# Retimed positions of the mLSTM work items for the first two half-sequences in branch_m's weave

A Trainium2 kernel in Tile, reviewed for correctness before it was run.

## The reference

~~~python
import math
import jax, jax.numpy as jnp
from jax import lax
import numpy as np
D_MODEL = 1024
BATCH = 1
SEQ = 1024
DEPTH = 1
MEM_LEN = 256
M_HEADS = 4
M_DQK = 128
M_DV = 256
CHUNK = 128
CONV_K = 4
D_HEADS = 8
D_HD = 64
D_DV = 2 * D_HD
Q_BLOCK = 128
C_HEADS = 4
C_DQK = 128
C_DV = 256
D_FF = 4 * D_MODEL
N_BRANCH = 3
EPS = 1e-6
M_QK_W = M_HEADS * M_DQK
M_V_W = M_HEADS * M_DV
D_Q_W = D_HEADS * 2 * D_HD
D_V_W = D_HEADS * D_DV
C_Q_W = C_HEADS * C_DQK
C_V_W = C_HEADS * C_DV
IN_SPLIT_SIZES = (M_QK_W, M_QK_W, M_V_W, M_HEADS, M_HEADS, M_V_W, D_Q_W, D_Q_W, D_V_W, C_Q_W)
IN_COLS = sum(IN_SPLIT_SIZES)
kernel_name = 'hybrid_mlstm_diffattn_memxattn_block'
def rms_norm(x, g):
    xf = x.astype(jnp.float32)
    y = xf * lax.rsqrt(jnp.mean(xf * xf, axis=-1, keepdims=True) + EPS)
    return (y * g.astype(jnp.float32)).astype(x.dtype)
def lambda_init(layer):
    return 0.8 - 0.6 * math.exp(-0.3 * layer)
def causal_depthwise_conv(x, w, b):
    c = x.shape[-1]
    y = lax.conv_general_dilated(x, w.astype(x.dtype).reshape(CONV_K, 1, c), window_strides=(1,),
                                 padding=[(CONV_K - 1, 0)], dimension_numbers=('NWC', 'WIO', 'NWC'),
                                 feature_group_count=c)
    return y + b.astype(x.dtype)
def mlstm_chunkwise(q, k, v, ig, fg_pre):
    bsz, seq, nh, dk = q.shape
    dv = v.shape[-1]
    nc = seq // CHUNK
    f32 = jnp.float32
    def to_chunks(t):
        t = t.astype(f32).reshape(bsz, nc, CHUNK, nh, -1)
        return t.transpose(1, 0, 3, 2, 4)
    qc = to_chunks(q * (dk ** -0.5))
    kc = to_chunks(k)
    vc = to_chunks(v)
    igc = to_chunks(ig[..., None])[..., 0]
    lfc = to_chunks(jax.nn.log_sigmoid(fg_pre.astype(f32))[..., None])[..., 0]
    causal = jnp.tril(jnp.ones((CHUNK, CHUNK), dtype=bool))
    def step(carry, xs):
        C, n, m = carry
        qq, kk, vv, ii, lf = xs
        bcum = jnp.cumsum(lf, axis=-1)
        logd = bcum[..., :, None] - bcum[..., None, :] + ii[..., None, :]
        logd = jnp.where(causal, logd, -jnp.inf)
        inter = bcum + m[..., None]
        m_loc = jnp.maximum(inter, jnp.max(logd, axis=-1))
        w_intra = jnp.exp(logd - m_loc[..., None])
        w_inter = jnp.exp(inter - m_loc)
        s = jnp.einsum('bhjd,bhsd->bhjs', qq, kk) * w_intra
        num = jnp.einsum('bhjs,bhsv->bhjv', s, vv) + w_inter[..., None] * jnp.einsum('bhjd,bhdv->bhjv', qq, C)
        den = jnp.sum(s, axis=-1) + w_inter * jnp.einsum('bhjd,bhd->bhj', qq, n)
        h = num / jnp.maximum(jnp.abs(den), jnp.exp(-m_loc))[..., None]
        b_end = bcum[..., -1]
        log_w = b_end[..., None] - bcum + ii
        m_new = jnp.maximum(b_end + m, jnp.max(log_w, axis=-1))
        w_s = jnp.exp(log_w - m_new[..., None])
        decay = jnp.exp(b_end + m - m_new)
        C_new = decay[..., None, None] * C + jnp.einsum('bhs,bhsd,bhsv->bhdv', w_s, kk, vv)
        n_new = decay[..., None] * n + jnp.einsum('bhs,bhsd->bhd', w_s, kk)
        return (C_new, n_new, m_new), h
    init = (jnp.zeros((bsz, nh, dk, dv), f32), jnp.zeros((bsz, nh, dk), f32), jnp.zeros((bsz, nh), f32))
    _, hc = lax.scan(step, init, (qc, kc, vc, igc, lfc))
    return hc.transpose(1, 0, 3, 2, 4).reshape(bsz, seq, nh, dv)
def diff_attention(q, k, v, q_g, k_g, lam, subln_g, lam_init):
    q = rms_norm(q, q_g)
    k = rms_norm(k, k_g)
    bsz, seq, nh, _, d = q.shape
    nb = seq // Q_BLOCK
    qb = q.reshape(bsz, nb, Q_BLOCK, nh, 2, d).transpose(1, 0, 3, 4, 2, 5)
    kt = k.transpose(0, 2, 3, 1, 4)
    vt = v.transpose(0, 2, 1, 3)
    kpos = jnp.arange(seq)
    scale = d ** -0.5
    def block(args):
        qblk, i = args
        s = jnp.einsum('bhcqd,bhckd->bhcqk', qblk, kt).astype(jnp.float32) * scale
        qpos = i * Q_BLOCK + jnp.arange(Q_BLOCK)
        s = jnp.where(kpos[None, :] <= qpos[:, None], s, -jnp.inf)
        p = jax.nn.softmax(s, axis=-1)
        a = p[:, :, 0] - lam * p[:, :, 1]
        return jnp.einsum('bhqk,bhkv->bhqv', a.astype(vt.dtype), vt)
    o = lax.map(block, (qb, jnp.arange(nb)))
    o = o.transpose(1, 0, 3, 2, 4).reshape(bsz, seq, nh, -1)
    o = rms_norm(o, subln_g) * (1.0 - lam_init)
    return o.reshape(bsz, seq, -1)
def memory_cross_attention(q, mem, mem_g, w_kv, q_g, k_g):
    bsz, seq, _ = q.shape
    qh = rms_norm(q.reshape(bsz, seq, C_HEADS, C_DQK), q_g)
    mkv = rms_norm(mem, mem_g) @ w_kv
    mk, mv = jnp.split(mkv, [C_Q_W], axis=-1)
    mk = rms_norm(mk.reshape(bsz, -1, C_HEADS, C_DQK), k_g)
    mv = mv.reshape(bsz, -1, C_HEADS, C_DV)
    s = jnp.einsum('bshd,bmhd->bhsm', qh, mk).astype(jnp.float32) * (C_DQK ** -0.5)
    p = jax.nn.softmax(s, axis=-1)
    o = jnp.einsum('bhsm,bmhv->bshv', p.astype(mv.dtype), mv)
    return o.reshape(bsz, seq, -1)
def setup_inputs(seed: int = 0) -> dict:
    key = jax.random.key(seed)
    ks = iter(jax.random.split(key, 40))
    def nrm(shape, scale):
        return scale * jax.random.normal(next(ks), shape, jnp.float32)
    def gain(shape):
        return 1.0 + nrm(shape, 0.02)
    L = DEPTH
    return {
        'x': nrm((BATCH, SEQ, D_MODEL), 1.0),
        'mem': nrm((BATCH, MEM_LEN, D_MODEL), 1.0),
        'norm_mix_g': gain((L, D_MODEL)),
        'w_in': nrm((L, D_MODEL, IN_COLS), D_MODEL ** -0.5),
        'b_igate': nrm((L, M_HEADS), 0.1),
        'b_fgate': jnp.linspace(3.0, 6.0, M_HEADS, dtype=jnp.float32)[None, :] + nrm((L, M_HEADS), 0.1),
        'conv_w': nrm((L, CONV_K, 2 * M_QK_W), CONV_K ** -0.5),
        'conv_b': nrm((L, 2 * M_QK_W), 0.02),
        'm_norm_g': gain((L, M_V_W)),
        'dq_norm_g': gain((L, D_HD)),
        'dk_norm_g': gain((L, D_HD)),
        'lam_q1': nrm((L, D_HD), 0.1),
        'lam_k1': nrm((L, D_HD), 0.1),
        'lam_q2': nrm((L, D_HD), 0.1),
        'lam_k2': nrm((L, D_HD), 0.1),
        'subln_g': gain((L, D_DV)),
        'cq_norm_g': gain((L, C_DQK)),
        'ck_norm_g': gain((L, C_DQK)),
        'mem_norm_g': gain((L, D_MODEL)),
        'w_mem_kv': nrm((L, D_MODEL, C_Q_W + C_V_W), D_MODEL ** -0.5),
        'w_gate': nrm((L, D_MODEL, N_BRANCH * D_MODEL), D_MODEL ** -0.5),
        'b_gate': nrm((L, N_BRANCH * D_MODEL), 0.02),
        'w_proj_m': nrm((L, M_V_W, D_MODEL), M_V_W ** -0.5),
        'w_proj_d': nrm((L, D_V_W, D_MODEL), D_V_W ** -0.5),
        'w_proj_c': nrm((L, C_V_W, D_MODEL), C_V_W ** -0.5),
        'w_out': nrm((L, D_MODEL, D_MODEL), D_MODEL ** -0.5),
        'norm_mlp_g': gain((L, D_MODEL)),
        'w_up': nrm((L, D_MODEL, D_FF), D_MODEL ** -0.5),
        'w_down': nrm((L, D_FF, D_MODEL), D_FF ** -0.5),
    }
def reference(x, mem, norm_mix_g, w_in, b_igate, b_fgate, conv_w, conv_b, m_norm_g, dq_norm_g, dk_norm_g,
              lam_q1, lam_k1, lam_q2, lam_k2, subln_g, cq_norm_g, ck_norm_g, mem_norm_g, w_mem_kv,
              w_gate, b_gate, w_proj_m, w_proj_d, w_proj_c, w_out, norm_mlp_g, w_up, w_down):
    split_idx = np.cumsum(np.array(IN_SPLIT_SIZES))[:-1].tolist()
    bsz, seq, _ = x.shape
    for l in range(DEPTH):
        h = rms_norm(x, norm_mix_g[l])
        proj = h @ w_in[l]
        mq, mk, mv, mi, mf, mo, dq, dk, dv, cq = jnp.split(proj, split_idx, axis=-1)
        qk = jax.nn.silu(causal_depthwise_conv(jnp.concatenate([mq, mk], axis=-1), conv_w[l], conv_b[l]))
        mq, mk = jnp.split(qk, 2, axis=-1)
        hm = mlstm_chunkwise(mq.reshape(bsz, seq, M_HEADS, M_DQK), mk.reshape(bsz, seq, M_HEADS, M_DQK),
                             mv.reshape(bsz, seq, M_HEADS, M_DV), mi + b_igate[l], mf + b_fgate[l]).astype(x.dtype)
        y_m = jax.nn.sigmoid(mo) * rms_norm(hm, m_norm_g[l].reshape(M_HEADS, M_DV)).reshape(bsz, seq, M_V_W)
        lam_i = lambda_init(l)
        lam = (jnp.exp(jnp.sum(lam_q1[l].astype(jnp.float32) * lam_k1[l].astype(jnp.float32)))
               - jnp.exp(jnp.sum(lam_q2[l].astype(jnp.float32) * lam_k2[l].astype(jnp.float32))) + lam_i)
        y_d = diff_attention(dq.reshape(bsz, seq, D_HEADS, 2, D_HD), dk.reshape(bsz, seq, D_HEADS, 2, D_HD),
                             dv.reshape(bsz, seq, D_HEADS, D_DV), dq_norm_g[l], dk_norm_g[l], lam,
                             subln_g[l], lam_i)
        y_c = memory_cross_attention(cq, mem, mem_norm_g[l], w_mem_kv[l], cq_norm_g[l], ck_norm_g[l])
        g_m, g_d, g_c = jnp.split(jax.nn.sigmoid(h @ w_gate[l] + b_gate[l]), N_BRANCH, axis=-1)
        merged = g_m * (y_m @ w_proj_m[l]) + g_d * (y_d @ w_proj_d[l]) + g_c * (y_c @ w_proj_c[l])
        x = x + merged @ w_out[l]
        h2 = rms_norm(x, norm_mlp_g[l])
        x = x + jnp.square(jax.nn.relu(h2 @ w_up[l])) @ w_down[l]
    return x
_drawn_inputs = setup_inputs
def setup_inputs(seed=0):
    import zlib
    import numpy as np
    out = dict(_drawn_inputs(seed))
    spreads = {}
    factors = {'norm_mix_g': 2.979,
     'b_igate': 64.0,
     'conv_b': 61.391,
     'm_norm_g': 46.861,
     'dq_norm_g': 6.212,
     'dk_norm_g': 6.11,
     'lam_k2': 3.673,
     'subln_g': 34.201,
     'cq_norm_g': 8.0,
     'ck_norm_g': 8.0,
     'mem_norm_g': 8.0,
     'b_gate': 8.0,
     'norm_mlp_g': 8.98}
    for name, (base, spread) in spreads.items():
        noise = np.random.default_rng([zlib.crc32(name.encode()), seed]).standard_normal(out[name].shape)
        drawn = base * np.exp(spread * noise) if base else spread * noise
        out[name] = __import__('jax').numpy.asarray(drawn.astype(out[name].dtype))
    for name, factor in factors.items():
        out[name] = (out[name] * factor).astype(out[name].dtype)
    return out
~~~

## The kernel before

This version passed the check below.

Parts that the change does not touch are left out, as marked.

~~~python
import math
from contextlib import ExitStack, contextmanager
import numpy as np
import concourse.bass as bass
import concourse.tile as tile
from concourse import mybir
from concourse.masks import make_identity
F32 = mybir.dt.float32
F32R = mybir.dt.float32r
AF = mybir.ActivationFunctionType
ALU = mybir.AluOpType
AX = mybir.AxisListType
PSUM = bass.MemoryType.PSUM
P = 128
D = 1024
S = 1024
NT = 8
NK = 8
EPS = 1e-6
NEG = -1.0e30
LAM_INIT = 0.8 - 0.6 * math.exp(-0.3 * 0)
R_MIX, R_MEM, R_MLP, R_MN, R_CB, R_CW, R_BG = 0, 8, 16, 24, 32, 40, 72
R_SUB, R_CQ, R_CK, R_DQ, R_DK, R_END = 96, 97, 98, 99, 100, 101
NG = 9
def f32(ap):
    return ap.bitcast(F32)
class Banks:
    def __init__(self, enter, name):
        self.pools = [enter(name=f"{name}{i}", bufs=1, space=PSUM) for i in range(8)]
    def tile(self, shape, dt, tag, name):
        return self.pools[int(tag[-1])].tile(shape, dt, tag=tag, name=name)
class Ring:
    def __init__(self, pools):
        self.pools, self.i = pools, -1
    def tile(self, *a, **k):
        self.i += 1
        return self.pools[self.i % len(self.pools)].tile(*a, **k)
# ... lines 38 to 45 left out
class Layer:
# ... lines 47 to 63 left out
    def other_tile(self):
        return self.pmm.tile([P, 512], F32, tag=f"mm{1 - self.nmm}", name=self.name("pr"))
    def po_tile(self):
        return self.ptp.tile([P, 512], F32, tag="tp", name=self.name("po"))
# ... lines 68 to 88 left out
    def rings(self, *spec):
        with ExitStack() as c:
            yield [
                Ring([c.enter_context(self.tc.tile_pool(name=f"{n}{i}", bufs=1)) for i in range(k)]) for n, k in spec
# ... lines 93 to 97 left out
    def load_w(self, src, n, kper):
# ... lines 99 to 101 left out
        for k0 in range(0, nk, kper):
            raw = self.rp.tile([P, kper * n], F32, tag="raw", name=self.name("raw"))
            nc.sync.dma_start(raw.rearrange("p (k n) -> p k n", k=kper), src[:, k0 : k0 + kper, :])
            t = self.wp.tile([P, 2, kper * n], F32R, tag="w", name=self.name("w"))
# ... lines 106 to 109 left out
    def mm_tile(self, n=512):
        self.nmm = (self.nmm + 1) % self.kmm
        return self.pmm.tile([P, 512], F32, tag=f"mm{self.nmm}", name=self.name("mm"))[:, 0:n]
    def tp_tile(self):
        return self.ptp.tile([P, 512], F32, tag="tp", name=self.name("tp"))
    def sc_tile(self):
        return self.psc.tile([P, 1024], F32, tag="sc", name=self.name("sc"))
# ... lines 117 to 139 left out
    def consts(self, tmp):
        nc, cp, a = self.nc, self.cp, self.a
        self.ident = cp.tile([P, P], F32, name="ident")
        make_identity(nc, self.ident)
        self.mhalf = cp.tile([P, 32], F32, name="mhalf")
        nc.gpsimd.memset(self.mhalf, -0.5)
        raw = tmp.tile([P, P], F32, name="vraw")
# ... lines 147 to 153 left out
        self.vec = cp.tile([P, R_END], F32, name="vec")
        nc.vector.tensor_copy(self.vec, ps[:, 0:R_END])
        v = self.vec
        self.dv = cp.tile([P, 40], F32, name="dv")
# ... lines 158 to 174 left out
    def w_raw(self, src, n, kper):
        out = []
        for k0 in range(0, src.shape[1], kper):
            r = self.rp.tile([P, kper * n], F32, tag="raw", name=self.name("raw"))
# ... lines 179 to 181 left out
    def w_split(self, raw, n, kper):
        t = self.wp.tile([P, 2, kper * n], F32R, tag="w", name=self.name("w"))
# ... lines 184 to 198 left out
    def phase_x(self, kv, tmp):
# ... lines 200 to 203 left out
        def load(src, tag):
            x = tmp.tile([P, D], F32, tag=tag, name=self.name(tag))
            self.S.dma_start(x, src)
            return x
        def square(x, tag="r1"):
            r = tmp.tile([P, 1], F32, tag=tag, name=self.name(tag))
            scr = tmp.tile([P, D], F32, tag="sq", name=self.name("scr"))
# ... lines 211 to 216 left out
        lv = tmp.tile([P, 256], F32, tag="lamv", name="lamv")
        self.S.dma_start(lv, a["lamv"].partition_broadcast(P))
        memT = tmp.tile([P, NK, 2, 256], F32R, tag="memT", name="memT")
        self.mkT = kv.tile([P, 4, 2, 256], F32R, name="mkT")
        self.mv = kv.tile([P, 2, 2, D], F32R, name="mv")
# ... lines 222 to 269 left out
        for t in range(2):
            kr.append(tmp.tile([P, 512], F32, tag="kr", name=self.name("kr")))
            A.activation(kr[t], ps[t], AF.Copy, scale=rm[t])
        def kr_norm():
            for t in range(2):
                scr = tmp.tile([P, D], F32, tag="sq", name=self.name("scr"))
                A.activation(scr[:, 0:512], kr[t], AF.Square)
                r4.append(tmp.tile([P, 4], F32, tag="r4", name=self.name("r4")))
# ... lines 278 to 345 left out
        pr = tmp.tile([P, 128], F32, tag="lamp", name="lamp")
# ... lines 347 to 356 left out
        self.S, self.V, self.A = nc.sync, nc.vector, nc.scalar
    def store_y(self, b, kt, hf, y):
        self.nc.sync.dma_start(self.yd[b][kt, :, hf * 512 : (hf + 1) * 512], y)
    def branch_c(self, pool):
        nc, a = self.nc, self.a
        V, A = self.V, self.A = InOrder(self.tc, nc.vector), InOrder(self.tc, nc.scalar)
# ... lines 363 to 366 left out
        def stream():
            for t in range(NT):
# ... lines 369 to 374 left out
                qr = pool.tile([P, 512], F32, tag="qr", name=self.name("cqr"))
                A.copy(qr, ps)
                scr = pool.tile([P, 512], F32, tag="cscr", name=self.name("cscr"))
                A.activation(scr, ps, AF.Square)
                r4 = pool.tile([P, 4], F32, tag="cr4", name=self.name("cr4"))
# ... lines 380 to 386 left out
        def turn(t):
# ... lines 388 to 390 left out
            qT = pool.tile([P, 2, 512], F32R, tag="cqT", name=self.name("cqT"))
            self.splits([(qT[:, 0], qT[:, 1], pt, self.gc)])
            Q[t].append(qT)
        def scores(t):
# ... lines 395 to 401 left out
            mx = pool.tile([P, 12], F32, tag="cmx", name=self.name("cmx"))
# ... lines 403 to 405 left out
        def exps(t):
            sc, mx = pr[t]
            r4 = Q[t][1]
            pe = pool.tile([P, D], F32, tag="cpe", name=self.name("cpe"))
# ... lines 410 to 422 left out
        def ptr(hf, h, j):
# ... lines 424 to 427 left out
            t = pool.tile([P, 2, 512], F32R, tag="cpT", name=self.name("cpT"))
            self.split2(t[:, 0], t[:, 1], pt)
            pT[hf, h, j] = t
        def values(hf, h):
# ... lines 432 to 439 left out
            for v in range(2):
                y = pool.tile([P, 512], F32, tag="y", name=self.name("yc"))
# ... lines 442 to 466 left out
    def gate_fetch(self, n):
        if n < NG * NK and n not in self.graw:
            g, k = divmod(n, NK)
            r = self.grp.tile([P, 512], F32, tag="raw", name=self.name("raw"))
            self.S.dma_start(r.rearrange("p (k n) -> p k n", k=2), self.a["wgate"][g][:, k : k + 2, :])
            self.graw[n], self.graw[n + 1] = r[:, 0:256], r[:, 256:512]
    def gate_load(self):
# ... lines 474 to 480 left out
        t = self.gwp.tile([P, 2, 256], F32R, tag="w", name=self.name("w"))
# ... lines 482 to 484 left out
    def gate_steps(self, runs):
        nc = self.nc
        g = 0
        for run in runs:
            for r in range(run):
# ... lines 490 to 492 left out
                for q in range(4):
# ... lines 494 to 506 left out
                    t = self.gpool.tile([P, 512], F32, tag="gt", name=self.name("gt"))
# ... lines 508 to 520 left out
    def m_gates(self, pool, gi, gf, ps):
        nc = self.nc
        V = nc.vector
        W = 32
        def tl(n):
            return pool.tile([W, P], F32, name=n)
# ... lines 527 to 549 left out
        two = pool.tile([W, 2], F32, name="g_two")
        V.tensor_copy(two[:, 0:1], ca[:, P - 1 : P])
        V.tensor_copy(two[:, 1:2], b[:, P - 1 : P])
        dr = nc.dram_tensor("g_dr", (W, 2), F32).ap()
        nc.sync.dma_start(dr, two)
        am = pool.tile([4, 8, 2], F32, name="g_am")
        nc.sync.dma_start(am, dr.rearrange("(t h) c -> h t c", h=4))
        yield
        am2 = pool.tile([4, 2, 8], F32, name="g_am2")
        V.tensor_copy(am2[:, 0], am[:, :, 0])
        V.tensor_copy(am2[:, 1], am[:, :, 1])
        m = pool.tile([4, 9], F32, name="g_m")
        V.memset(m, 0.0)
        V.tensor_tensor_scan(m[:, 1:9], am2[:, 0], am2[:, 1], 0.0, op0=ALU.max, op1=ALU.add)
        dm = nc.dram_tensor("g_dm", (8, 4), F32).ap()
        nc.sync.dma_start(dm.rearrange("t h -> h t"), m[:, 0:8])
        mp = pool.tile([W, 4], F32, name="g_mp")
# ... lines 567 to 578 left out
        self.dng = nc.dram_tensor("g_dng", (W, P), F32).ap()
        self.dwi = nc.dram_tensor("g_dwi", (W, P), F32).ap()
        dd = nc.dram_tensor("g_dd", (1, W), F32).ap()
# ... lines 582 to 584 left out
        self.decay = pool.tile([P, W], F32, name="g_dec")
# ... lines 586 to 588 left out
    def m_gates2(self, pool, ps2):
        W = 32
        for j, t in enumerate(self.bwa):
            self.pin(self.nc.tensor.transpose(ps2[:, j * W : (j + 1) * W], t, self.ident[0:W, 0:W]))
        self.gcol = pool.tile([P, 3 * W], F32, name="g_col")
        self.pin(self.nc.scalar.copy(self.gcol, ps2[:, 0 : 3 * W]))
    def m_first(self, gp, wrp, sxp, wop, evp, pbk):
        nc, a = self.nc, self.a
        self.pinned = True
        V, S, A, G = (InOrder(self.tc, e) for e in (nc.vector, nc.sync, nc.scalar, nc.gpsimd))
        self.V, self.S, self.A = V, S, A
        W = 32
        gi = gp.tile([P, W], F32, name="gi")
        gf = gp.tile([P, W], F32, name="gf")
        gb = gp.tile([P, 8], F32, name="gbias")
        nc.sync.dma_start(gb, a["gbias"].partition_broadcast(P))
        va = self.va = [gp.tile([P, 2, 258], F32R, name=f"va{t}") for t in range(8)]
        wqk, wv = self.wqk, self.wv = {}, {}
        def pieces(d, hd, src, n, wait):
# ... lines 608 to 610 left out
            while k < NK or rq:
                while k < NK and len(rq) < wait:
                    raw = wrp.tile([P, 528], F32, tag="wraw", name=self.name("raw"))
# ... lines 614 to 617 left out
                for i in range(2):
                    t = self.wp.tile([P, 2, 264], F32R, tag="w", name=self.name("w"))
# ... lines 620 to 631 left out
        def raw():
            n = len(raws)
            if n < len(srcs):
                r = wrp.tile([P, 8, P], F32, tag="wraw", name=self.name("wraw"))
# ... lines 636 to 647 left out
        def wsp():
            m = len(Ws)
            if m < len(srcs):
                wo = wop.tile([P, 7, 2, P], F32R, tag="wo", name=self.name("wo"))
                split(wo[:, :, 0], wo[:, :, 1], raws[m][:, 1:8])
                Ws.append(wo)
        B = {}
        def whole(q, e):
            b = B[q] = evp.tile([P, 4, 512], F32, tag="ev", name=self.name("hb"))
# ... lines 657 to 664 left out
        def low(q):
            sx = sxp[q].tile([P, 4, 2, 512], F32R, tag="sx", name=self.name("sx"))
# ... lines 667 to 669 left out
        gt = sxp[3].tile([P, 8, 2, 256], F32R, tag="sx", name=self.name("gws"))
# ... lines 671 to 675 left out
        class GR:
            def tile(_, shape, dt, tag, name):
                return wrp.tile(shape, dt, tag="wraw", name=name)
        class GT:
            def tile(_, shape, dt, tag, name):
                return gp.tile(shape, dt, tag=tag, name=name)
# ... lines 682 to 721 left out
        full = lambda pool, tag, n: pool.tile([P, n], F32, tag=tag, name=self.name("bk"))
# ... lines 723 to 725 left out
        N = len(srcs)
# ... lines 727 to 747 left out
        for r, (d, f0, _) in enumerate(units):
# ... lines 749 to 760 left out
            e = evp.tile([P, 4, 512], F32, tag="ev", name=self.name("ev"))
# ... lines 762 to 783 left out
    def branch_m(self, pool, tail):
        nc, a = self.nc, self.a
        V, G = nc.vector, nc.gpsimd
        W = 32
# ... lines 788 to 790 left out
        def fetch():
# ... lines 792 to 795 left out
            if todo:
                l, s, n = todo.pop(0)
                raw = self.rp.tile([P, 528], F32, tag="raw", name=self.name("raw"))
                nc.sync.dma_start(raw[:, 0 : 2 * n].rearrange("p (k n) -> p k n", k=2), s)
                rq.append((l, raw, n))
        def one():
# ... lines 802 to 805 left out
            t = self.wp.tile([P, 2, 264], F32R, tag="w", name=self.name("w"))
# ... lines 807 to 811 left out
        H = {}
# ... lines 813 to 832 left out
        def conv(hd, hf, j, ps):
            h = H[hd, hf]
            x = pool.tile([P, 515], F32, tag="pre", name=self.name("pre"))
# ... lines 836 to 842 left out
            c = pool.tile([P, 512], F32, tag="cv", name=self.name("cv"))
# ... lines 844 to 849 left out
            th = pool.tile([P, 512], F32, tag="cth", name=self.name("cth"))
# ... lines 851 to 854 left out
            t = pool.tile([P, 2, 512], F32R, tag=("qh", "kh")[j], name=self.name(("qh", "kh")[j]))
# ... lines 856 to 860 left out
        def inter(hd, hf, part=2):
            h = H[hd, hf]
            if part != 1:
                wib = h["wib"] = pool.tile([P, 512], F32, tag="wib", name=self.name("wib"))
# ... lines 865 to 872 left out
            qp = pool.tile([P, 2, 512], F32R, tag="qp", name=self.name("qp"))
            self.split(qp[:, 0], qp[:, 1], wib, 0.25 * 128.0**-0.5)
            h["qp"] = qp
        def krows(hd, hf):
# ... lines 877 to 881 left out
            ks = pool.tile([P, 2, 512], F32R, tag="ks", name=self.name("ks"))
# ... lines 883 to 889 left out
        def decays(hd, hf, part=2):
            h = H[hd, hf]
            if part != 1:
                ngb = h["ngb"] = pool.tile([P, 512], F32, tag="ngb", name=self.name("ngb"))
# ... lines 894 to 898 left out
                return
            ngb = h["ngb"]
            V.tensor_add(
                ngb.rearrange("p (t j) -> p t j", t=4), ngb.rearrange("p (t j) -> p t j", t=4),
                self.tmaskT.unsqueeze(1).broadcast_to([P, 4, P]),
            )
            for i in range(4):
                s = slice(i * P, (i + 1) * P)
                r = 2 * W + hf * 16 + hd + i * 4
                i = nc.scalar.activation(ngb[:, s], ngb[:, s], AF.Exp, bias=self.gcol[:, r : r + 1])
                if hd == 3:
                    self.pin(i)
        def scores(hd, hf):
            h = H[hd, hf]
            qh, kh, ngb = h[0], h[1], h["ngb"]
            st = self.tp_tile()
            for i in range(4):
                s = slice(i * P, (i + 1) * P)
                self.mm3(st[:, s], (kh[:, 0, s], kh[:, 1, s]), (qh[:, 0, s], qh[:, 1, s]), True, True)
            V.tensor_mul(ngb, ngb, st)
            pT = pool.tile([P, 2, 512], F32R, tag="mpT", name=self.name("mpT"))
            self.split(pT[:, 0], pT[:, 1], ngb)
            h["pT"] = pT
        def chunk(hd, hf, i):
            h = H[hd, hf]
            t = hf * 4 + i
            if i == 0:
                h["hS"] = pool.tile([P, 4, 256], F32, tag="hS", name=self.name("hS"))
                h["ss"] = pool.tile([P, 8], F32, tag="hss", name=self.name("hss"))
            hS, ss, pT, qp, ks = (h[n] for n in ("hS", "ss", "pT", "qp", "ks"))
            r = hf * 16 + hd + i * 4
            s = slice(i * P, (i + 1) * P)
            v = va[t]
            sc = self.sc_tile()
            num, up = sc[:, 0:258], sc[:, 512:770]
            C, Ch = H.get("C"), H.get("Ch")
            if t < NT - 1:
                self.mm3(up, (ks[:, 0, s], ks[:, 1, s]), (v[:, 0], v[:, 1]), True, True)
            self.mm3(num, (pT[:, 0, s], pT[:, 1, s]), (v[:, 0], v[:, 1]), True, t == 0)
            if t > 0:
                self.mm3(num, (qp[:, 0, s], qp[:, 1, s]), (Ch[:, 0], Ch[:, 1]), False, True)
            if t < NT - 1:
                Cn = pool.tile([P, 258], F32, tag="C", name=self.name("C"))
                if t == 0:
                    V.tensor_copy(Cn, up)
                else:
                    V.scalar_tensor_tensor(
                        out=Cn, in0=C, scalar=self.decay[:, r : r + 1], in1=up, op0=ALU.mult, op1=ALU.add
                    )
                Ch = pool.tile([P, 2, 258], F32R, tag="Ch", name=self.name("Ch"))
                self.split(Ch[:, 0], Ch[:, 1], Cn)
                H["C"], H["Ch"] = Cn, Ch
            den = pool.tile([P, 1], F32, tag="den", name=self.name("den"))
            nc.scalar.activation(den, num[:, 256:257], AF.Abs)
            V.tensor_max(den, den, self.gcol[:, r : r + 1])
            V.reciprocal(den, den)
            nc.scalar.activation(hS[:, i], num[:, 0:256], AF.Copy, scale=den)
            scr = pool.tile([P, 256], F32, tag="mscr", name=self.name("mscr"))
            nc.scalar.activation(scr, hS[:, i], AF.Square, accum_out=ss[:, i : i + 1])
            if i == 3:
                self.rsqrt_mean(ss[:, 4:8], ss[:, 0:4], 256, 4)
        def final(hd, hf, m):
            h = H[hd, hf]
            hS, ss = h["hS"], h["ss"]
            if m == 0:
                for i in range(4):
                    self.pin(V.tensor_scalar_mul(hS[:, i], hS[:, i], ss[:, 4 + i : 5 + i]))
                return
            m -= 1
            tho = h["tho"][m]
            pt = self.tp_tile()
            for i in range(4):
                self.transpose(pt[:, i * P : (i + 1) * P], hS[:, i, m * P : (m + 1) * P])
            V.scalar_tensor_tensor(out=tho, in0=tho, scalar=1.0, in1=pt, op0=ALU.add, op1=ALU.mult)
            y = pool.tile([P, 512], F32, tag="y", name=self.name("ym"))
            f = hd * 2 + m
            nc.scalar.activation(y, tho, AF.Copy, scale=self.gmn[:, f : f + 1])
            self.store_y(0, f, hf, y)
        def ogates(hd, hf):
            for m in range(2):
                t = pool.tile([P, 512], F32, tag="tho", name=self.name("tho"))
                nc.sync.dma_start(t, self.thd[hd * 2 + m, :, hf * 512 : (hf + 1) * 512])
                H[hd, hf]["tho"].append(t)
        filler = self.gates
        def stream():
            for n in range(8):
                hd, hf = heads[n // 2], n % 2
                H[hd, hf] = {"pre": [], "cv": [], "tho": []}
                for j in range(2):
                    yield from f_tile(wqk[hd], j, hf, lambda ps: conv(hd, hf, j, ps))
                if hd != 3:
                    for i in range(4):
                        yield from v_tile(hd, hf * 4 + i)
                if n == 0:
                    for _ in range(32):
                        next(filler)
                        yield
            for _ in range(tail * 32):
                next(filler)
                yield
        def more(hd):
            src.extend([(wqk, hd, a["wmqk"][hd], 256), (wv, hd, a["wmv"][hd], 256)])
        items = []
        add = lambda p, f, *x: items.append((p, lambda: f(*x)))
        while self.gate_n < 2 * NK:
            self.gate_load()
        more(2)
        for k in range(16):
            add((2 + 4 * k) if k < 8 else 34 + 3 * (k - 8), one)
        for b, hd in ((112, 1), (208, 0)):
            add(b + 2, more, hd)
            for k in range(16):
                add(b + 4 + (7 * k) // 2, one)
        for n in range(8):
            hd, hf = heads[n // 2], n % 2
            if n == 0:
                add(1, decays, hd, hf, 0)
                add(1, inter, hd, hf, 0)
                add(4, decays, hd, hf, 1)
                add(13, inter, hd, hf, 1)
                kt, st, ch, fi = 28, 32, (36, 40, 44, 48), (60, 68, 74)
            elif n == 1:
                add(62, inter, hd, hf)
                add(70, decays, hd, hf)
                kt, st, ch, fi = 72, 76, (81, 89, 97, 105), (114, 120, 126)
            else:
                e = 112 + 48 * (n - 2)
                add(e - 8, inter, hd, hf)
                add(e - 2, decays, hd, hf)
                kt, st = e - 4, e + 3
                ch, fi = (e + 7, e + 11, e + 15, e + 21), (e + 33, e + 44, e + 50)
            add(kt, krows, hd, hf)
            add(st, scores, hd, hf)
            for i in range(4):
                add(ch[i], chunk, hd, hf, i)
            add(ch[2], ogates, hd, hf)
            for i in range(3):
                add(fi[i], final, hd, hf, i)
        self.weave(stream(), items)
        self.pinned = False
    def d_weights(self):
        raw = {}
        def load(hd, k):
            r = self.rp.tile([P, 768], F32, tag="raw", name=self.name("raw"))
            self.nc.sync.dma_start(r.rearrange("p (k n) -> p k n", k=2), self.a["wd"][hd][:, k : k + 2, :])
            raw[hd, k], raw[hd, k + 1] = r[:, 0:384], r[:, 384:768]
        self.dw = {}
        for hd in range(8):
            self.dw[hd] = []
            for k in range(NK):
                if k % 2 == 0:
                    if (hd, k) not in raw:
                        load(hd, k)
                    nx = (hd, k + 2) if k + 2 < NK else (hd + 1, 0)
                    if nx[0] < 8 and nx not in raw and hd + k > 0:
                        load(*nx)
                t = self.wp.tile([P, 2, 384], F32R, tag="w", name=self.name("w"))
                self.split2(t[:, 0], t[:, 1], raw.pop((hd, k)))
                self.dw[hd].append((t[:, 0], t[:, 1]))
                yield
    def d_gemm(self, pool, kv):
        nc = self.nc
        V, A = self.V, self.A
        self.after, self.prep = [], []
        kls = [pool.tile([P, 2, 512], F32R, tag=f"dkl{i}", name=f"dkl{i}") for i in range(4)]
        for t in kls:
            nc.gpsimd.memset(f32(t[64:128, 0]), 0.0)
            nc.gpsimd.memset(f32(t[0:64, 1]), 0.0)
        def turns(rw, rr, vh, j, rest):
            qT = pool.tile([P, 2, 512], F32R, tag="dq", name=self.name("dq"))
            kd = pool.tile([P, 2, 512], F32R, tag="dk", name=self.name("dk"))
            kl = kls[j % 4]
            own = (slice(0, 64), slice(64, 128))
            def turn(c):
                pt = self.other_tile()
                for i in range(4):
                    self.transpose(pt[:, i * P : (i + 1) * P], rw[:, i, 2 * c : 2 * c + 2].rearrange("p a d -> p (a d)"))
                return pt
            def q_():
                pt = turn(0)
                for c in range(2):
                    A.activation(qT[own[c], c], pt[own[c]], AF.Copy, scale=self.gd[own[c]])
                for c in range(2):
                    V.scalar_tensor_tensor(
                        out=qT[own[1 - c], c], in0=pt[own[c]], scalar=self.gd[own[c]], in1=f32(qT[own[c], c]),
                        op0=ALU.mult, op1=ALU.subtract,
                    )
            def scale():
                k_ = rw[:, :, 2:4]
                V.tensor_mul(k_, k_, rr[:, :, 2:4].unsqueeze(3).broadcast_to([P, 4, 2, 64]))
            def k_():
                pt = turn(1)
                for c in range(2):
                    A.copy(kd[own[c], c], pt[own[c]])
                for c in range(2):
                    V.tensor_sub(kl[own[c], c], pt[own[c]], f32(kd[own[c], c]))
            def twice():
                for c in range(2):
                    nc.sync.dma_start(f32(kd[own[1 - c], c]), f32(kd[own[c], c]))
                kv.append((qT, kd, kl, vh, rr))
            none = lambda: None
            return [(rest, q_, scale), (none, k_, none), (none, twice, none)]
        def evict(ps, i, rw, vh, rr, j):
            v = pool.tile([P, 2, P], F32R, tag="dv", name=self.name("dv"))
            self.split2(v[:, 0], v[:, 1], ps[:, 256:384])
            A.copy(rw[:, i], ps[:, 0:256].rearrange("p (a d) -> p a d", a=4))
            scr = pool.tile([P, 256], F32, tag="dscr", name=self.name("dscr"))
            A.activation(scr, ps[:, 0:256], AF.Square)
            vh.append(v)
            def rest():
                V.tensor_reduce(rr[:, i], scr.rearrange("p (a d) -> p a d", a=4), axis=AX.X, op=ALU.add)
                if i == 3:
                    rl = rr.rearrange("p a b -> p (a b)")
                    self.rsqrt_mean(rl, rl, 64, 16)
            if i == 3:
                self.prep = turns(rw, rr, vh, j, rest)
            else:
                self.after.append(rest)
        for j in range(16):
            hd, hf = divmod(j, 2)
            w = self.dw[hd]
            rr = pool.tile([P, 4, 4], F32, tag="drr", name=self.name("drr"))
            rw = pool.tile([P, 4, 4, 64], F32, tag="draw", name=self.name("draw"))
            vh = []
            for i in range(4):
                s = slice((hf * 4 + i) * P, (hf * 4 + i + 1) * P)
                ps = self.mm_tile(384)
                for k in range(NK):
                    self.mm3(ps, (self.hT[:, k, 0, s], self.hT[:, k, 1, s]), w[k], k == 0, k == NK - 1)
                    if k < NK - 1:
                        yield True
                evict(ps, i, rw, vh, rr, j)
                yield True
    def branch_d(self, pool, dw):
        nc = self.nc
        self.pinned = True
        V, A = self.V, self.A = InOrder(self.tc, nc.vector), InOrder(self.tc, nc.scalar)
        kv, oS, info, sums = [], {}, {}, {}
        gemm = self.d_gemm(pool, kv)
        gates = self.gates
        NS = 64
        def fill(n):
            for _ in range(n):
                if next(gemm, None) is None and self.gdone < (NG - 1) * 32:
                    next(gates)
# ... lines 1144 to 1157 left out
        def scores(s, c):
# ... lines 1159 to 1162 left out
            if c == 0:
                info[s] = [
                    [pool.tile([P, D], F32, tag=f"dpe{q}", name=self.name("dpe")) for q in range(2)],
                    pool.tile([P, 8], F32, tag="dst", name=self.name("dst")),
# ... lines 1167 to 1199 left out
        def turn(s, h2):
# ... lines 1201 to 1206 left out
            aT = pool.tile([P, 2, 512], F32R, tag="daT", name=self.name("daT"))
# ... lines 1208 to 1213 left out
        def values(s):
# ... lines 1215 to 1229 left out
            if i == 0:
                oS[s // 4] = pool.tile([P, 4, P], F32, tag="doS", name=self.name("doS"))
# ... lines 1232 to 1236 left out
        def norm(hh, part):
            o = oS[hh]
            if part == 0:
                scr = pool.tile([P, 512], F32, tag="dscr2", name=self.name("dscr2"))
                A.activation(scr, o.rearrange("p a d -> p (a d)"), AF.Square)
                sums[hh] = scr
            if part == 1:
                so = pool.tile([P, 4], F32, tag="dso", name=self.name("dso"))
# ... lines 1245 to 1249 left out
            if part == 3:
# ... lines 1251 to 1253 left out
                y = pool.tile([P, 512], F32, tag="y", name=self.name("yd"))
# ... lines 1255 to 1325 left out
    PROD = ((0, 0), (1, 2), (4, 4), (5, 5), (2, 6), (3, 3), (6, 1))
    PASSES = (
# ... lines 1328 to 1333 left out
    def mlp(self, one, gl, sp, rb, ssq, E):
        tc, nc, a = self.tc, self.nc, self.a
        V0, S0, A0, G0 = nc.vector, nc.sync, nc.scalar, nc.gpsimd
        V, S, A, G = (InOrder(tc, e) for e in (V0, S0, A0, G0))
# ... lines 1338 to 1355 left out
        def raw(S=S):
            n = len(raws)
            if n < len(srcs):
                r = wrp.tile([P, 8, P], F32, tag="wraw", name=self.name("wraw"))
# ... lines 1360 to 1368 left out
        def wsp(A=A, V=V):
            m = len(W)
            if m < len(srcs):
                wo = wop.tile([P, 7, 2, P], F32R, tag="wo", name=self.name("wo"))
# ... lines 1373 to 1377 left out
        def sums(b, V=V, G=G):
            t = xtp.tile([P, 4, 512], F32, tag="xt", name=self.name("xts"))
# ... lines 1380 to 1384 left out
        X = {}
        def up_x(kp, A=A, V=V, G=G):
            b = xrp.tile([P, 4, 512], F32, tag="xr", name=self.name("xr"))
# ... lines 1388 to 1390 left out
            xo = slots[kp].tile([P, 7, 2, 512], F32R, tag="xo", name=self.name("xo"))
# ... lines 1392 to 1398 left out
        def down_load(q):
# ... lines 1400 to 1404 left out
            for p_, tag, i, n in pools:
                t = p_.tile([P, n, 2, 512], F32R, tag=tag, name=self.name("xd"))
# ... lines 1407 to 1432 left out
        def tl(n):
            return ev.tile([P, 512], F32, tag=n, name=self.name(n))
# ... lines 1435 to 1456 left out
        def sq(u, cs):
            b = hid[u] = xrp.tile([P, 4, 512], F32, tag="xr", name=self.name("rq"))
# ... lines 1459 to 1468 left out
        tt = top.tile([P, 2704], F32, tag="top", name="pt_dg")
        dg = tt[:, 1536:2560].rearrange("p (t n) -> p t n", t=NT)
        ones = tt[:, 2560:2688]
        G0.memset(ones, 1.0)
        st = tt[:, 2688 : 2688 + NT]
        def rstd():
            bank = yield
            ps = self.pw.tile([P, 512], F32, tag=bank, name=self.name("px"))
            for t in range(NT):
                self.mm(ps[:, t : t + 1], ssq[:, t * P : (t + 1) * P], ones[:, 0:1], start=True, stop=True)
            V.tensor_copy(st, ps[:, 0:NT])
            G.tensor_scalar(st, st, 1.0 / D, EPS, op0=ALU.mult, op1=ALU.add)
            G.tensor_tensor(out=st, in0=st, in1=self.mhalf[:, 0:NT], op=ALU.pow)
            bank = yield
            for t in range(NT):
                V.tensor_scalar_mul(dg[:, t], self.ident, st[:, t : t + 1])
            for hf in range(2):
                bank = yield
                ps = self.pw.tile([P, 512], F32, tag=bank, name=self.name("px"))
# ... lines 1488 to 1517 left out
        def acc_tiles(g):
            if g == 0:
                t = [acc0.tile([P, 512], F32, name=f"acc{i}") for i in range(8)]
                accs["x"] = t.pop()
            if g == 1:
                t = [tl(n) for n in ("u2", "c11", "u3", "c21")]
                r = one.tile([P, D], F32, tag="rb2", name="acc_rb")
                t += [r[:, 0:512], r[:, 512:], accs["x"]]
            if g == 2:
                x = xrp.tile([P, 4, 512], F32, tag="xr", name="acc_xr")
                y = xtp.tile([P, 4, 512], F32, tag="xt", name="acc_xt")
                t = [y[:, i] for i in range(4)] + [x[:, i] for i in range(3)]
            if g == 3:
                t = []
                for p_, tag in ((gl[0], "gl"), (gl[1], "gl"), (sp, "ssq")):
                    x = p_.tile([P, 2, 512], F32, tag=tag, name=self.name("acc_y"))
                    t += [x[:, 0], x[:, 1]]
                t.append(top.tile([P, 512], F32, tag="top", name="acc_t"))
# ... lines 1536 to 1542 left out
        for r, (u, kps, ph) in enumerate(runs):
            bank = lambda j: f"p{(7 * r + j + 4) % 8}"
            ps = [self.pw.tile([P, 512], F32, tag=bank(j), name=self.name(f"p{j}")) for j in range(7)]
            for run in (kps[0:1], kps[1:2], kps[2:4]) if r == last else [(q,) for q in kps]:
# ... lines 1547 to 1553 left out
                if r == 0 and run[-1] == kps[-1]:
                    part = [tt[:, i * 512 : (i + 1) * 512] for i in range(3)]
                    for g_ in gl:
                        q_ = g_.tile([P, D], F32, tag="gl", name=self.name("pt"))
# ... lines 1558 to 1667 left out
    def k_tiles(self, pool, rawp, src):
        out = []
        for k in range(NK):
            raw = rawp.tile([P, D], F32, tag="kraw", name=self.name("kraw"))
            self.nc.sync.dma_start(raw, src[k])
            t = pool.tile([P, 2, D], F32R, tag="kt", name=self.name("kt"))
# ... lines 1674 to 1694 left out
    def tail(self):
        tc, nc, a = self.tc, self.nc, self.a
        V, G = nc.vector, nc.gpsimd
        half = lambda d, f, hf: d[f, :, hf * 512 : (hf + 1) * 512]
        cut = lambda t, i, hf: t[:, i, hf * 512 : (hf + 1) * 512]
        def fetch(d, f, hf):
            t = self.gl.tile([P, 512], F32, tag="gl", name=self.name("gl"))
# ... lines 1702 to 1704 left out
        with ExitStack() as c0:
            E = lambda *x, **k: c0.enter_context(tc.tile_pool(*x, **k))
            one = E(name="tone", bufs=1)
            rb = one.tile([P, D], F32, tag="rb2", name="rb2")
            sp = E(name="ssq", bufs=1)
            ssq = sp.tile([P, D], F32, tag="ssq", name="ssq")
            gl = [E(name=f"gl{i}", bufs=1) for i in range(2)]
            self.gl = Ring(gl)
            with ExitStack() as c1:
                E = lambda *x, **k: c1.enter_context(tc.tile_pool(*x, **k))
                self.pmm, self.kmm, self.nmm = Banks(E, "pmm2"), 8, 3
                if True:
# ... lines 1717 to 1719 left out
                    hole = E(name="hole", bufs=1).tile([P, 7 * 256], F32, name="hole")
# ... lines 1721 to 1726 left out
                    hi = [[mtp.tile([P, 512], F32R, name=f"mh{k}_{hf}") for hf in range(2)] for k in range(NK)]
                    mg, lo = {}, {}
                    for bi, b in enumerate((2, 0, 1)):
                        ys = self.k_tiles(ysp, rawp, self.yd[b])
                        for g in range(4):
                            def merge(m, hf, ps):
                                ft = g * 2 + m
                                t = fetch(self.gdr, b * 8 + ft, hf)
                                if bi == 0:
                                    mg[ft, hf] = mlp.tile([P, 512], F32, tag="ml", name=self.name("mg"))
# ... lines 1737 to 1740 left out
                                if bi == 2:
                                    V.tensor_add(t, mg[ft, hf], t)
                                    lo[ft, hf] = mlp.tile([P, 512], F32R, tag="ml", name=self.name("ml"))
# ... lines 1744 to 1746 left out
                    for g in range(4):
                        def res(m, hf, ps):
# ... lines 1749 to 1755 left out
                            else:
                                q = op.tile([P, 512], F32, tag="sq", name=self.name("sq"))
                                nc.scalar.activation(q, x, AF.Square)
                                G.tensor_add(ssq[:, s], ssq[:, s], q)
                            h = op.tile([P, 512], F32, tag="h2", name=self.name("h2"))
# ... lines 1761 to 1764 left out
            self.pw = Banks(lambda *x, **k: c9.enter_context(tc.tile_pool(*x, **k)), "pw")
            self.mlp(one, gl, sp, rb, ssq, lambda *x, **k: c9.enter_context(tc.tile_pool(*x, **k)))
            c9.close()
    def run(self):
        tc, nc = self.tc, self.nc
        with ExitStack() as ctx:
            E = lambda *x, **k: ctx.enter_context(tc.tile_pool(*x, **k))
            self.cp = E(name="consts", bufs=1)
            with tc.tile_pool(name="ctmp", bufs=1) as ctmp, tc.tile_pool(name="ptc", bufs=1, space=PSUM) as self.ptp:
                self.consts(ctmp)
            c = self.cp
            self.one0 = c.tile([P, 2], F32, name="one0")
            self.zero2 = c.tile([P, 2], F32, name="zero2")
# ... lines 1778 to 1780 left out
            self.tmaskT = c.tile([P, P], F32, name="tmaskT")
# ... lines 1782 to 1786 left out
            dt = lambda n, s: nc.dram_tensor(n, s, F32).ap()
# ... lines 1788 to 1793 left out
            with ExitStack() as c1:
                E1 = lambda *x, **k: c1.enter_context(tc.tile_pool(*x, **k))
# ... lines 1796 to 1798 left out
                self.psc = sct.enter_context(tc.tile_pool(name="psc", bufs=2, space=PSUM))
                hp = E1(name="hp", bufs=1)
                self.hT = hp.tile([P, NK, 2, S], F32R, name="hT")
                with ExitStack() as c2:
                    E2 = lambda *x, **k: c2.enter_context(tc.tile_pool(*x, **k))
# ... lines 1804 to 1806 left out
                    with tc.tile_pool(name="ptmp", bufs=1) as tmp0, tc.tile_pool(name="ptmp2", bufs=2) as tmp, tc.tile_pool(name="ptmp8", bufs=8) as tmp8:
                        class T:
                            def tile(_, shape, dt, tag, name):
                                p = tmp8 if tag in ("xk", "r1") else tmp if tag in ("mx", "sq", "r4", "kr", "rm") else tmp0
                                return p.tile(shape, dt, tag=tag, name=name)
                        self.phase_x(kv, T())
                    self.gates = self.gate_steps((1, 1, 1, 1, 1, 4))
                    with tc.tile_pool(name="rpc", bufs=2) as self.grp, tc.tile_pool(name="pc", bufs=2) as pc, tc.tile_pool(name="pc1", bufs=1) as pc1, tc.tile_pool(name="pc3", bufs=3) as pc3, tc.tile_pool(name="pc4", bufs=8) as pc4, tc.tile_pool(name="wpc", bufs=8) as self.gwp:
                        class T2:
                            def tile(_, shape, dt, tag, name):
                                p = {"cpe": pc4, "cpT": pc3, "cscr": pc1, "gt": pc1, "cqT": pc1}.get(tag, pc)
                                return p.tile(shape, dt, tag=tag, name=name)
                        self.gpool = T2()
                        self.branch_c(T2())
                with ExitStack() as c3:
                    E3 = lambda *x, **k: c3.enter_context(tc.tile_pool(*x, **k))
# ... lines 1823 to 1825 left out
                    with ExitStack() as c4:
                        E4 = lambda *x, **k: c4.enter_context(tc.tile_pool(*x, **k))
# ... lines 1828 to 1839 left out
                    class T3:
                        def tile(_, shape, dt, tag, name):
                            p = pm3 if tag == "pre" else pm2 if tag == "tho" else pm if tag in ("gt", "ngb", "wib", "cv", "Ch", "C", "hss", "den") else pm1
                            return p.tile(shape, dt, tag=tag, name=name)
                    self.gpool, self.gwp, self.grp = T3(), self.wp, self.rp
                    self.branch_m(T3(), 1)
                with self.rings(("rpg", 2), ("ptm", 1), ("wpg", 14)) as (self.rp, ptm, self.wp):
                    self.grp = self.rp
                    dw = self.d_weights()
                    with tc.tile_pool(name="pg", bufs=2) as self.gpool, ExitStack() as c5:
                        self.gwp = Ring([c5.enter_context(tc.tile_pool(name=f"wpq{i}", bufs=1, side="right")) for i in range(8)])
# ... lines 1851 to 1855 left out
                    with tc.tile_pool(name="pd", bufs=2) as pd, tc.tile_pool(name="pd3", bufs=3) as pd3, tc.tile_pool(name="pdm", bufs=1) as pdm, tc.tile_pool(name="pd5", bufs=2) as pd5, tc.tile_pool(name="pdv", bufs=5) as pdv, tc.tile_pool(name="pdv2", bufs=17) as pdv2, tc.tile_pool(name="pd4", bufs=4) as pd4:
                        self.tmask = ptm.tile([P, D], F32, name="tmask")
# ... lines 1858 to 1862 left out
                        class T4:
                            def tile(_, shape, dt, tag, name):
                                tag = "dscr2" if tag == "gt" else tag
                                p = pd5 if tag == "draw" else pdv if tag == "drr" else pdv2 if tag == "dv" else pd4 if tag == "dk" else pdm if tag.startswith("dkl") else pdm if tag == "dpe1" else pd3 if tag in ("daT", "dst") else pdm if tag in ("dscr", "dscr2", "y") else pd
                                return p.tile(shape, dt, tag=tag, name=name)
                        self.gpool = T4()
                        self.branch_d(T4(), dw)
                    with tc.tile_pool(name="pgh", bufs=2) as self.gpool:
# ... lines 1871 to 1873 left out
_IN_SHAPES = {}
# ... lines 1875 to 1914 left out
def kernel(**inputs):
# ... lines 1916 to 1920 left out
    for k, v in w.items():
        v = np.ascontiguousarray(v)
        arrays[f"in_{k}"] = v
        args[k] = nc.dram_tensor(f"in_{k}", v.shape, mybir.dt.from_np(v.dtype), kind="ExternalInput").ap()
    out = nc.dram_tensor("out_0", (NK, P, S), F32, kind="ExternalOutput").ap()
# ... lines 1926 to 1930 left out
~~~

## The change

The mLSTM branch weaves small work items (key rows, scores, recurrence chunks, output finals) into a stream of projection matmuls, each item at a numbered step. The change moves the items of the first head's two halves (n = 0 and n = 1) a few steps later. Each item's inputs then have more time to be ready, and TensorE waits less on VectorE and ScalarE. The arithmetic, the tiles and the steady-state schedule for n ≥ 2 stay as they were.

~~~diff
--- before.py
+++ after.py
@@ -1015,13 +1015,13 @@
                 add(1, decays, hd, hf, 0)
                 add(1, inter, hd, hf, 0)
                 add(4, decays, hd, hf, 1)
                 add(13, inter, hd, hf, 1)
-                kt, st, ch, fi = 28, 32, (36, 40, 44, 48), (60, 68, 74)
+                kt, st, ch, fi = 32, 35, (39, 43, 47, 51), (62, 72, 78)
             elif n == 1:
                 add(62, inter, hd, hf)
                 add(70, decays, hd, hf)
-                kt, st, ch, fi = 72, 76, (81, 89, 97, 105), (114, 120, 126)
+                kt, st, ch, fi = 77, 80, (85, 93, 101, 107), (117, 124, 130)
             else:
                 e = 112 + 48 * (n - 2)
                 add(e - 8, inter, hd, hf)
                 add(e - 2, decays, hd, hf)
~~~

## The check

The check is the build for the chip, then a run in the instruction-level simulator with its race detector on. The run must end, and the outputs must be finite and agree with the reference within bounds. The ways it can end:

A. it passes
B. a data race: two accesses to the same memory (SBUF, PSUM or DRAM) that nothing orders, a PSUM bank conflict among them
C. a semaphore race: a wait that different increments can meet, or an increment or clear that is not ordered with a wait and can change what the wait sees
D. deadlock or hang: instructions wait on each other for ever, whether the build finds the cycle, the simulator stops, or the run times out
E. NaN or inf turns up in an output or on the way
F. wrong values: finite, but they differ from the reference by more than the check allows
G. a read of memory that was never written or still holds another tile's data, or an access out of bounds
H. the build refuses the kernel: no space, an operand or instruction that the hardware rules do not allow, or a check of the builder such as low-precision accumulation
I. the chip stops the program with an error

## The review, before the run

Only program order changes. Operands, shapes, dtypes, accumulation flags and DRAM layouts are untouched, and Tile derives the semaphores from the new order. What can break is slot availability against an order that the kernel fixes itself (`self.pinned = True`, `self.pin(...)`).

**Step positions.** n=0 streams 16 + 32 steps and n=1 streams 16, so n=2 runs from step 64 to 112 and e = 112. For n=2: inter 104, krows 108, decays 110, scores 115, chunks 119, 123, 127, 133.

**n=0, now 32, 35, 39–51, 62/72/78.** `ks`, `qp` and `mpT` of n=0 are last read at 51. Their n=1 successors are written at 77, 62 and 80. `hS` of n=0 is last read at 78 and next written at 85. Safe.

**n=1 inputs.** Scores move from 76 to 80, level with the conv that writes n=2's `kh` (64 + 16 = 80). If `kh` has one slot, that write now waits for scores(1). `qh` already had this inversion (conv at 72, scores at 76) and passed. Nothing on TensorE before scores(1) needs the new `kh`. Probably safe.

**n=1 recurrence.** chunk(1,3) at 107 follows inter(2) at 104, as 105 did before. It precedes krows(2) at 108 and scores(2) at 115, so `ks` and `mpT` are free in time. Safe.

**`tho`.** ogates(2) at 127 now precedes final(1,2) at 130. The load is a plain `nc.sync.dma_start`, so it can wait for its slot while other DMAs pass. Safe.

**`hS` and the `sc` PSUM tiles (least trust).** `hS` falls to `else pm1` in T3. The pool's `bufs` is not visible. The name, and the SBUF already held (`hT` alone is 64 KiB per partition, plus `va` and the split weights), point to one slot.

`sc_tile` takes two banks. `psc` has `bufs=2` where it is shown. With mm and tp banks also needed, two such tiles are about all that the eight banks allow.

Order before the change:
- chunk(2,0) 119
- final(1,1) 120
- chunk(2,1) 123
- final(1,2) 126
- chunk(2,2) 127

The first write of n=2's `hS` (`nc.scalar.activation(hS[:, i], num[:, 0:256], AF.Copy, scale=den)` in chunk(2,0)) must wait until n=1's `hS` is released. Its last reader is the transposes of final(1,2). Meanwhile chunk(2,0) and chunk(2,1) hold both `sc` slots, and TensorE still reaches final(1,2) at 126, one step before chunk(2,2) asks for a third. That works by one step.

Order after the change:
- final(1,0) 117
- chunk(2,0) 119
- chunk(2,1) 123
- final(1,1) 124
- chunk(2,2) 127
- final(1,2) 130

chunk(2,2) opens with `self.mm3(up, ...)` into a new `sc` tile, which needs chunk(2,0)'s slot. That slot stays held until the `hS` activation has read `num`. The activation waits for n=1's `hS`, and so for `self.transpose(pt[...], hS[:, i, ...])` in final(1,2). If matmuls and transposes are pinned in program order, as the weave and the explicit pin in `m_gates2` suggest, those transposes come after chunk(2,2)'s matmul on TensorE.

The cycle is: chunk(2,2) matmul → `sc` slot → `hS` write → `hS` slot → final(1,2) transposes → chunk(2,2) matmul. The scheduler cannot break it by reordering unpinned ScalarE work. The build should report it.

For n ≥ 2 the last final is at e+50 and the next chunk at e+55, so only the n=1/n=2 seam is exposed.

**Races, NaN, values.** Tile tracks every access, no tile loses its initialisation, and no formula changes.

The forecast rests on one slot for `hS` and on pinned TensorE order. With two `hS` slots this cycle would not close.

A 24%, B 1%, C 1%, D 70%, E 0.5%, F 1%, G 1%, H 1%, I 0.5%

Forecast: D.

## The result

The version deadlocked.

~~~text
DeadlockException: Deadlock detected!
Tile raw_814_6058 (needed by I-6059, InstDMACopy from kernel.py::471) is waiting for a slot of tag 'raw' of pool 'rpm2' (bufs=1); all of that tag's slots are held by raw_649_4999.
Tile w_695_5216 (needed by I-5217, InstTensorCopy from kernel.py::78) is waiting for a slot of tag 'w' of pool 'wpb1' (bufs=1); all of that tag's slots are held by w_432_3629.
Tile w_696_5228 (needed by I-5229, InstTensorCopy from kernel.py::78) is waiting for a slot of tag 'w' of pool 'wpb0' (bufs=1); all of that tag's slots are held by w_434_3642.
Tile raw_817_6066 (needed by I-6067, InstDMACopy from kernel.py::471) is waiting for a slot of tag 'raw' of pool 'rpm3' (bufs=1); all of that tag's slots are held by raw_650_5001.
Tile w_697_5245 (needed by I-5246, InstTensorCopy from kernel.py::78) is waiting for a slot of tag 'w' of pool 'wpa0' (bufs=1); all of that tag's slots are held by w_440_3676.
Tile w_699_5262 (needed by I-5263, InstTensorCopy from kernel.py::78) is waiting for a slot of tag 'w' of pool 'wpa1' (bufs=1); all of that tag's slots are held by w_450_3718.
Tile w_700_5277 (needed by I-5278, InstTensorCopy from kernel.py::78) is waiting for a slot of tag 'w' of pool 'wpa2' (bufs=1); all of that tag's slots are held by w_456_3754.
Tile w_704_5298 (needed by I-5299, InstTensorCopy from kernel.py::78) is waiting for a slot of tag 'w' of pool 'wpa3' (bufs=1); all of that tag's slots are held by w_457_3766.
Tile w_709_5336 (needed by I-5337, InstTensorCopy from kernel.py::78) is waiting for a slot of tag 'w' of pool 'wpa4' (bufs=1); all of that tag's slots are held by w_527_4232.
Tile w_712_5358 (needed by I-5359, InstTensorCopy from kernel.py::78) is waiting for a slot of tag 'w' of pool 'wpa5' (bufs=1); all of that tag's slots are held by w_528_4248.
Tile wib_701_5285 (needed by I-5286, InstDMACopy from kernel.py::865) is waiting for a slot of tag 'wib' of pool 'pm' (bufs=2); all of that tag's slots are held by wib_581_4536, wib_633_4891.
Tile ngb_710_5339 (needed by I-5340, InstDMACopy from kernel.py::894) is waiting for a slot of tag 'ngb' of pool 'pm' (bufs=2); all of that tag's slots are held by ngb_590_4590, ngb_640_4939.
Tile hS_529_4251 (needed by I-4269, InstActivation from kernel.py::955) is waiting for a slot of tag 'hS' of pool 'pm1' (bufs=1); all of that tag's slots are held by hS_489_3985.
Tile raw_810_6048 (needed b
  line 1926, in kernel: with tile.TileContext(nc) as tc:
~~~

## The repair

A later version passed the same check. Against the failing version:

~~~diff
--- before.py
+++ after.py
@@ -1014,19 +1014,19 @@
             if n == 0:
                 add(1, decays, hd, hf, 0)
                 add(1, inter, hd, hf, 0)
                 add(4, decays, hd, hf, 1)
                 add(13, inter, hd, hf, 1)
                 kt, st, ch, fi = 32, 35, (39, 43, 47, 51), (62, 72, 78)
             elif n == 1:
                 add(62, inter, hd, hf)
                 add(70, decays, hd, hf)
-                kt, st, ch, fi = 77, 80, (85, 93, 101, 107), (117, 124, 130)
+                kt, st, ch, fi = 77, 80, (84, 91, 98, 104), (112, 118, 123)
             else:
                 e = 112 + 48 * (n - 2)
                 add(e - 8, inter, hd, hf)
                 add(e - 2, decays, hd, hf)
                 kt, st = e - 4, e + 3
                 ch, fi = (e + 7, e + 11, e + 15, e + 21), (e + 33, e + 44, e + 50)
             add(kt, krows, hd, hf)
             add(st, scores, hd, hf)
             for i in range(4):
~~~

## Why

**The lines.** Two lines in `branch_m` matter together. For n=1, `fi` went from `(114, 120, 126)` to `(117, 124, 130)`. For n=2, e = 112, and the unchanged chunk positions are 119, 123, 127 and 133. The last final of n=1 therefore moved from just before chunk(2,2) to just after it.

**Code order in the failing version:**
- 117: final(1,0)
- 119: chunk(2,0)
- 123: chunk(2,1)
- 124: final(1,1)
- 127: chunk(2,2)
- 130: final(1,2)

**Which trips the message names.** The visible list says that an `hS` tile waits on pool `pm1`, `bufs=1`, held by an earlier `hS`. One `hS` is made per n. Only at n=1/n=2 does the next `hS` write come before the previous trip's last final:
- n=0 ends at 78, before chunk(1,0) at 85.
- For n ≥ 2 the last final is at e+50, before the next chunk at e+55.

By elimination, the holder is n=1's tile and the waiter is n=2's.

**The cycle.**
1. chunk(2,0) comes first in code. Its first write to `hS` is `nc.scalar.activation(hS[:, i], num[:, 0:256], AF.Copy, scale=den)`. It waits for n=1's tile, whose last readers are the transposes of final(1,2).
2. Until that activation runs, `num` stays live, so chunk(2,0) keeps its `sc` tile. chunk(2,1) takes the second. `psc` is made with `bufs=2` where `run` shows it.
3. chunk(2,2) needs a third `sc` tile for `self.mm3(up, ...)`. It waits for chunk(2,0)'s.
4. final(1,2) comes later in code. With TensorE held to code order, its transposes stand behind chunk(2,2)'s matmuls.

So `hS` waits on final(1,2), which waits on chunk(2,2), which waits on `sc`, which waits on the `hS` write.

The version before had step 1 too: chunk(2,0) at 119 already preceded final(1,2) at 126. It passed because TensorE met final(1,2) before it needed a third `sc` tile. One step of slack existed, and the change removed it.

The waiting `raw`, `w`, `wib` and `ngb` tiles fit work piling up behind a stopped TensorE. Nothing in the change touches their slot counts.

**The repair.** It changes one line. The part that matters is the last `fi` entry, 130 to 123, which puts final(1,2) ahead of chunk(2,2) at 127 again, with four steps to spare. This cures the order: the transposes run, `hS` is released, chunk(2,0) drains and its `sc` slot returns.

The earlier `ch` positions and the first two finals are not needed to break this cycle. The last chunk at 107 already preceded every final. Moving only the last final back to 126 should suffice (not run).

The retimed n=0 line and n=1's `kt, st = 77, 80` stay in the passing version, so they are not enough to cause the fault.

**Not settled.** The printed list is cut off, and no `sc` waiter is visible in it. The lines just before the call of `branch_m` are left out and could remake `psc`; two slots fit both runs, since two chunks ahead of final(1,2) passed and three did not. The bodies of `weave`, `mm3`, `transpose` and `pin` are left out, so TensorE's fixed order is inferred from `self.pinned`, from the explicit pins, and from the scheduler's failure to reorder its way out. The crossing of 127 also moved ogates(2), at the same step, ahead of final(1,2). No run separates the two. However, ogates(2) only loads `tho` by a plain `nc.sync.dma_start`, and nothing in final(1,2) needs it.

## On a chip

This version never reaches a chip, because the build stops. If the same order were issued with semaphore waits, TensorE would stand at chunk(2,2)'s matmul for ever: the Trainium skill's page on debugging hangs gives an unsatisfiable set of waits as a cause of hangs, and its PSUM page says matmuls start in program order. No run on a chip is shown.

## The review in hindsight

The review chose the right letter and the right cycle. The deciding step was to merge n=1's finals and n=2's chunks into one list and see that "chunk(2,2) opens with `self.mm3(up, ...)` into a new `sc` tile" before final(1,2). It also explained why the old order passed: "That works by one step." The repair agrees, since it moves the last final back below 127.

The slot count of `hS` was inferred from the pool name and the SBUF already held, and was marked as the condition of the forecast. The message confirms it: pool `pm1`, `bufs=1`. The two `sc` slots rest on the `bufs=2` printed for `psc` in `run` and on the review's bank argument, because lines that could remake the pool for `branch_m` are left out.

Of the places called safe or probably safe, n=0's positions and krows and scores of n=1 at 77 and 80 remain unchanged in the version that passed. The repair moved chunk(1,3) and put final(1,2) back ahead of ogates(2), so that run does not test those two judgements.

## What to carry to other kernels

When hand-placed steps of a pipeline are moved, merge the items of neighbouring trips into one list and check each single-slot tile: the last reader of the old tile must not come after an instruction on the same in-order engine that is blocked by the new tile's writer. Count how many slots of other tiles the blocked work keeps alive; here two PSUM slots let exactly two chunks pass before the old tile's last reader had to run. Check the seam between special-cased first trips and the steady formula, where a shift of four steps removed a margin of one.
